# Staggered SBUF placement for the output phase, with gaps between memory regions and token pairs interleaved in the turned merge operand

A Trainium2 kernel in raw Bass, reviewed for correctness before it was run.

## The reference

~~~python
import math
import jax, jax.numpy as jnp
from jax import lax
import numpy as np
D_MODEL = 2048
BATCH = 1
SEQ = 512
DEPTH = 1
A_HEADS = 8
A_HEAD_DIM = 64
A_V_DIM = 2 * A_HEAD_DIM
A_WIDTH = A_HEADS * A_V_DIM
B_HEADS = 8
B_Q_LORA = 512
B_KV_LORA = 512
B_NOPE = 128
B_ROPE = 64
B_V_DIM = 128
B_WIDTH = B_HEADS * B_V_DIM
N_BRANCH = 2
ROPE_THETA = 10000.0
NORM_EPS = 1e-6
SUBLN_EPS = 1e-5
Q_BLOCK = 128
A_Q_COLS = A_HEADS * 2 * A_HEAD_DIM
A_K_COLS = A_HEADS * 2 * A_HEAD_DIM
A_V_COLS = A_WIDTH
A_G_COLS = A_WIDTH
B_CQ_COLS = B_Q_LORA
B_CKV_COLS = B_KV_LORA
B_KR_COLS = B_ROPE
B_G_COLS = B_WIDTH
MERGE_COLS = N_BRANCH * D_MODEL
_SIZES = [A_Q_COLS, A_K_COLS, A_V_COLS, A_G_COLS, B_CQ_COLS, B_CKV_COLS, B_KR_COLS, B_G_COLS, MERGE_COLS]
IN_COLS = sum(_SIZES)
SPLIT_POINTS = [int(v) for v in np.cumsum(_SIZES)[:-1]]
kernel_name = "hybrid_diffattn_mla_gated_encoder"
def _rmsnorm(x, g, eps=NORM_EPS):
    xf = x.astype(jnp.float32)
    y = xf * lax.rsqrt(jnp.mean(xf * xf, axis=-1, keepdims=True) + eps)
    return y.astype(x.dtype) * g
def _lambda_init(layer_idx):
    return 0.8 - 0.6 * math.exp(-0.3 * layer_idx)
def _alibi_slopes(n_heads):
    return jnp.asarray([2.0 ** (-8.0 * (h + 1) / n_heads) for h in range(n_heads)], dtype=jnp.float32)
def _rope_cos_sin(pos):
    half = B_ROPE // 2
    inv = ROPE_THETA ** (-jnp.arange(half, dtype=jnp.float32) / half)
    ang = pos.astype(jnp.float32)[..., None] * inv
    return jnp.cos(ang), jnp.sin(ang)
def _apply_rope(t, cos, sin):
    half = t.shape[-1] // 2
    t1 = t[..., :half].astype(jnp.float32)
    t2 = t[..., half:].astype(jnp.float32)
    out = jnp.concatenate([t1 * cos - t2 * sin, t1 * sin + t2 * cos], axis=-1)
    return out.astype(t.dtype)
def _to_blocks(t):
    b, s = t.shape[0], t.shape[1]
    nb = s // Q_BLOCK
    return t.reshape(b, nb, Q_BLOCK, *t.shape[2:]).swapaxes(0, 1)
def _from_blocks(t):
    nb, b = t.shape[0], t.shape[1]
    return t.swapaxes(0, 1).reshape(b, nb * Q_BLOCK, *t.shape[3:])
def _diff_attention(q1, q2, k1, k2, v, pos_f, lam, slopes):
    scale = A_HEAD_DIM ** -0.5
    def one_block(args):
        qb1, qb2, pb = args
        dist = jnp.abs(pb[:, :, None] - pos_f[:, None, :])
        bias = -slopes[None, :, None, None] * dist[:, None]
        s1 = jnp.einsum('bqhd,bkhd->bhqk', qb1, k1).astype(jnp.float32) * scale + bias
        s2 = jnp.einsum('bqhd,bkhd->bhqk', qb2, k2).astype(jnp.float32) * scale + bias
        p = jax.nn.softmax(s1, axis=-1) - lam * jax.nn.softmax(s2, axis=-1)
        return jnp.einsum('bhqk,bkhe->bqhe', p.astype(v.dtype), v)
    out = lax.map(one_block, (_to_blocks(q1), _to_blocks(q2), _to_blocks(pos_f)))
    return _from_blocks(out)
def _mla_attention(q_nope, q_rope, k_nope, k_rope, v):
    scale = (B_NOPE + B_ROPE) ** -0.5
    def one_block(args):
        qn, qr = args
        s = (jnp.einsum('bqhd,bkhd->bhqk', qn, k_nope)
             + jnp.einsum('bqhr,bkr->bhqk', qr, k_rope)).astype(jnp.float32) * scale
        p = jax.nn.softmax(s, axis=-1)
        return jnp.einsum('bhqk,bkhe->bqhe', p.astype(v.dtype), v)
    out = lax.map(one_block, (_to_blocks(q_nope), _to_blocks(q_rope)))
    return _from_blocks(out)
def setup_inputs(seed: int = 0) -> dict:
    key = jax.random.key(seed)
    ks = jax.random.split(key, 20)
    f32 = jnp.float32
    nrm = lambda k, shape, fan_in: jax.random.normal(k, shape, f32) * (fan_in ** -0.5)
    gain = lambda k, shape: 1.0 + 0.02 * jax.random.normal(k, shape, f32)
    x = jax.random.normal(ks[0], (BATCH, SEQ, D_MODEL), f32)
    offsets = jax.random.randint(ks[1], (BATCH, 1), 0, 1024, dtype=jnp.int32)
    positions = (jnp.arange(SEQ, dtype=jnp.int32)[None, :] + offsets).astype(jnp.int32)
    return {
        "x": x,
        "positions": positions,
        "norm_g": gain(ks[2], (DEPTH, D_MODEL)),
        "w_in": nrm(ks[3], (DEPTH, D_MODEL, IN_COLS), D_MODEL),
        "lam_q1": 0.1 * jax.random.normal(ks[4], (DEPTH, A_HEAD_DIM), f32),
        "lam_k1": 0.1 * jax.random.normal(ks[5], (DEPTH, A_HEAD_DIM), f32),
        "lam_q2": 0.1 * jax.random.normal(ks[6], (DEPTH, A_HEAD_DIM), f32),
        "lam_k2": 0.1 * jax.random.normal(ks[7], (DEPTH, A_HEAD_DIM), f32),
        "a_subln_g": gain(ks[8], (DEPTH, A_V_DIM)),
        "w_oa": nrm(ks[9], (DEPTH, A_WIDTH, D_MODEL), A_WIDTH),
        "q_norm_g": gain(ks[10], (DEPTH, B_Q_LORA)),
        "w_uq": nrm(ks[11], (DEPTH, B_Q_LORA, B_HEADS * (B_NOPE + B_ROPE)), B_Q_LORA),
        "kv_norm_g": gain(ks[12], (DEPTH, B_KV_LORA)),
        "w_ukv": nrm(ks[13], (DEPTH, B_KV_LORA, B_HEADS * (B_NOPE + B_V_DIM)), B_KV_LORA),
        "w_ob": nrm(ks[14], (DEPTH, B_WIDTH, D_MODEL), B_WIDTH),
        "w_out": nrm(ks[15], (DEPTH, D_MODEL, D_MODEL), D_MODEL),
        "final_g": gain(ks[16], (D_MODEL,)),
    }
def reference(x, positions, norm_g, w_in, lam_q1, lam_k1, lam_q2, lam_k2, a_subln_g, w_oa,
              q_norm_g, w_uq, kv_norm_g, w_ukv, w_ob, w_out, final_g):
    b, s, _ = x.shape
    pos_f = positions.astype(jnp.float32)
    slopes = _alibi_slopes(A_HEADS)
    cos, sin = _rope_cos_sin(positions)
    for layer in range(DEPTH):
        lam_init = _lambda_init(layer)
        h = _rmsnorm(x, norm_g[layer])
        proj = h @ w_in[layer]
        aq, ak, av, ag, cq, ckv, kr, bg, mg = jnp.split(proj, SPLIT_POINTS, axis=-1)
        aq = aq.reshape(b, s, A_HEADS, 2, A_HEAD_DIM)
        ak = ak.reshape(b, s, A_HEADS, 2, A_HEAD_DIM)
        av = av.reshape(b, s, A_HEADS, A_V_DIM)
        lam = (jnp.exp(jnp.sum(lam_q1[layer].astype(jnp.float32) * lam_k1[layer].astype(jnp.float32)))
               - jnp.exp(jnp.sum(lam_q2[layer].astype(jnp.float32) * lam_k2[layer].astype(jnp.float32)))
               + lam_init)
        oa = _diff_attention(aq[..., 0, :], aq[..., 1, :], ak[..., 0, :], ak[..., 1, :], av,
                             pos_f, lam, slopes)
        oa = _rmsnorm(oa, a_subln_g[layer], SUBLN_EPS) * (1.0 - lam_init)
        ya = (oa.reshape(b, s, A_WIDTH) * jax.nn.silu(ag)) @ w_oa[layer]
        q = (_rmsnorm(cq, q_norm_g[layer]) @ w_uq[layer]).reshape(b, s, B_HEADS, B_NOPE + B_ROPE)
        kv = (_rmsnorm(ckv, kv_norm_g[layer]) @ w_ukv[layer]).reshape(b, s, B_HEADS, B_NOPE + B_V_DIM)
        q_nope, q_rope = q[..., :B_NOPE], q[..., B_NOPE:]
        k_nope, vb = kv[..., :B_NOPE], kv[..., B_NOPE:]
        q_rope = _apply_rope(q_rope, cos[:, :, None, :], sin[:, :, None, :])
        k_rope = _apply_rope(kr, cos, sin)
        ob = _mla_attention(q_nope, q_rope, k_nope, k_rope, vb)
        yb = (ob.reshape(b, s, B_WIDTH) * jax.nn.silu(bg)) @ w_ob[layer]
        ga, gb = jnp.split(mg, 2, axis=-1)
        merged = jax.nn.sigmoid(ga) * ya + jax.nn.sigmoid(gb) * yb
        x = x + merged @ w_out[layer]
    return _rmsnorm(x, final_g)
_drawn_inputs = setup_inputs
def setup_inputs(seed=0):
    import zlib
    import numpy as np
    out = dict(_drawn_inputs(seed))
    spreads = {}
    factors = {'norm_g': 5.261,
     'lam_k1': 6.959,
     'lam_q2': 7.335,
     'lam_k2': 2.81,
     'a_subln_g': 8.0,
     'q_norm_g': 8.0,
     'kv_norm_g': 8.0,
     'final_g': 2.904}
    for name, (base, spread) in spreads.items():
        noise = np.random.default_rng([zlib.crc32(name.encode()), seed]).standard_normal(out[name].shape)
        drawn = base * np.exp(spread * noise) if base else spread * noise
        out[name] = __import__('jax').numpy.asarray(drawn.astype(out[name].dtype))
    for name, factor in factors.items():
        out[name] = (out[name] * factor).astype(out[name].dtype)
    return out
~~~

## The kernel before

This version passed the check below.

Parts that the change does not touch are left out, as marked.

~~~python
import math
from collections import namedtuple
from contextlib import ExitStack
import concourse.bass as bass
from concourse import mybir
F32 = mybir.dt.float32
F32R = mybir.dt.float32r
I32 = mybir.dt.int32
ALU = mybir.AluOpType
ACT = mybir.ActivationFunctionType
AX_X = mybir.AxisListType.X
P = 128
SEQ, D_MODEL = 512, 2048
TOK = SEQ // P
KT = D_MODEL // P
HEADS = 8
A_DIM, B_NOPE, B_ROPE = 64, 128, 64
LORA = 512
LT = LORA // P
AQ, AK, AV, AG = 0, 1024, 2048, 3072
CQ, CKV, KR, BG, MG = 4096, 4608, 5120, 5184, 6208
A_SCALE = A_DIM ** -0.5
B_SCALE = (B_NOPE + B_ROPE) ** -0.5
LAM_INIT = 0.8 - 0.6 * math.exp(-0.3 * 0)
SLOPE0, SLOPE_RATIO = 2.0 ** (-8.0 / HEADS), 2.0 ** (-8.0 / HEADS)
NORM_EPS, SUBLN_EPS = 1e-6, 1e-5
SLOTS = 4
AHEAD = 2
A_STEPS, C_STEPS, B_STEPS = 6, 8, 4
A_READS = 3
A_READ0 = HEADS * A_READS
C0 = HEADS * A_STEPS
KR_STEP, VB_STEP = 2, 4
C_TURN_AT = (4, 4, 5, 5, 8, 9, 10, 11)
C_TURN_BANK = (2, 3, 4, 5, 2, 3, 2, 3)
VB_COPIES = 2 * 4
B_READS = 3
B_READ0 = A_READ0 + 1
B0 = C0 + C_STEPS
Y0 = B0 + B_STEPS * HEADS - 2
Y_UNITS = [(0, 0), (1, 0), (0, 1), (1, 1), (2, 0), (2, 1), (3, 0), (3, 1)]
U_STEPS = 4
Y_STEPS = U_STEPS * len(Y_UNITS)
Y_END = Y0 + Y_STEPS
TURN_AT = {13: (0, 1), 14: (2, 3), 17: (4, 5), 18: (6, 7), 25: (8, 9), 26: (10, 11)}
TURN_OUT = (12, 13, 14, 15)
GATED_AT = {2: (8, 9), 3: (12,), 4: (10, 11, 13), 5: (14, 15)}
HALF_T, HALF_K = SEQ // 2, KT // 2
M_GROUPS, GROUP = 5, 1024
OUT_G = M_GROUPS
M_RAW, M_HI = 6, 3
OWN_RAW = 4
V_SPLIT = 4
PASSES = [("V0", 0, range(V_SPLIT)), ("V", 0, range(V_SPLIT, HALF_K)), ("V1", 0, range(V_SPLIT))]
PASSES += [(kind, g, range(HALF_K)) for g in range(M_GROUPS) for kind in ("X", "Y")]
L_STEPS = KT // 4
OUT_PASSES = [("C", OUT_G, range(L_STEPS)), ("X", OUT_G, range(HALF_K)), ("Y", OUT_G, range(HALF_K)),
              ("L", OUT_G, range(L_STEPS))]
MID = 512
class MergeStep:
    def __init__(self, n, kind, g, i, first, final, n_sums):
        self.n, self.kind, self.g, self.k = n, kind, g, i
        self.hi = n % M_HI
        self.first, self.final = first, final
        self.sums = n_sums
        self.parts = 3 if kind == "X" else 4
def merge_steps():
    steps, n_sums = [], 0
    for kind, g, ks in PASSES + OUT_PASSES:
        for i in ks:
            n_sums += kind in ("X", "Y")
            steps.append(MergeStep(len(steps), kind, g, i, i == ks[0], i == ks[-1], n_sums))
    n_merge = len(steps) - sum(len(ks) for _, _, ks in OUT_PASSES)
    turn = [0] * M_RAW
    free = [0] * OWN_RAW + [HALF_K + V_SPLIT] * (M_RAW - OWN_RAW)
    for st in steps:
        if st.n == n_merge:
            free = [0] * OWN_RAW + [n_merge + L_STEPS] * (M_RAW - OWN_RAW)
        shared = HALF_K + V_SPLIT <= st.n < n_merge - M_RAW or n_merge + L_STEPS <= st.n < len(steps) - L_STEPS
        slots = range(M_RAW if shared else OWN_RAW)
        if st.n == len(steps) - L_STEPS - 1:
            slots = range(OWN_RAW, M_RAW)
        st.raw = min(slots, key=lambda slot: free[slot])
        turn[st.raw] += 1
        st.landed, st.free_at = 32 * turn[st.raw], free[st.raw]
        free[st.raw] = st.n + 1
        if st.n >= n_merge:
            st.hi = (st.n - n_merge) % M_HI
    steps[-1].hi = M_HI
    return steps, n_merge
MERGE, N_MERGE = merge_steps()
OUT0, N_ALL = N_MERGE, len(MERGE)
MID_SPLIT, MID_END = OUT0 + L_STEPS + HALF_K, OUT0 + L_STEPS + 2 * HALF_K
V_STEPS = HALF_K + V_SPLIT
V_HALF = HALF_K - 1
def end_of(kind, g):
    return max(st.n for st in MERGE if st.kind == kind and st.g == g) + 1
FIRST_END = [end_of("X", g) for g in range(M_GROUPS + 1)]
SECOND_END = [end_of("Y", g) for g in range(M_GROUPS + 1)]
SHARED_END = max(st.n for st in MERGE[:N_MERGE] if st.raw >= OWN_RAW) + 1
LATE_AT = (N_MERGE - 3, N_MERGE - 2)
LOW_FIRST = [V_STEPS + i for i in range(4)] + SECOND_END[:M_GROUPS - 1]
LOW_FIRST += [OUT0 + L_STEPS + i for i in range(3)] + [MID_SPLIT]
assert SHARED_END < LATE_AT[0]
UNIT_PAIR = [0, 1, 2, 3, 4, 5, 6, 7, 4, 5, 6, 7, 0, 1, 2, 3]
UNIT_BANK = [2, 3, 4, 5, 6, 7, 4, 5, 6, 7, 4, 5, 6, 7, 4, 5]
EARLY_UNITS = 6
TURN_X_AT = {0: (6,), 1: (7,), 2: (8, 9, 10, 11), 3: (12, 13, 14, 15)}
RAW_AT, SUMS_AT, S12_LO_AT, S34_LO_AT = 4, 5, 6, 7
S12_HI_AT, S34_HI_AT, STORE_A21_AT = 5, 6, 4
C_SQUARE_AT, C_SCALE_AT, C_VAR_AT = (8, 9, 12, 13), (11, 12, 15, 16), (10, 14)
# ... lines 112 to 114 left out
GATED_ORDER = [head for step in sorted(GATED_AT) for head in GATED_AT[step]]
HALVED = (0, 3)
def his_by(n):
    return n + 1 + sum(s <= n for s in HALVED)
WARM_UP, WARM_UP_TURN = 20, 2
ROUND_1 = 1.5 * 2.0 ** 23
ROUND_2048 = 1.5 * 2.0 ** 34
PI_DOWN = 3.1415925
FINAL_STORES = [(1, "last", slice(3 * SEQ, 4 * SEQ)), (2, "start", slice(0, MID))]
X_PARTS = [(0, slice(0, D_MODEL // 2)), (0, slice(D_MODEL // 2, D_MODEL)), (1, slice(0, D_MODEL // 2)),
           (1, slice(D_MODEL // 2, D_MODEL)), (2, slice(0, D_MODEL)), (3, slice(0, D_MODEL))]
X_SPLIT = 2
X_HOME = [2, 3, 0, 1]
HALF_PIECE = SEQ
class Piece:
    def __init__(self, first, loop=0, stride=0):
        self.first = first
        self.slot = first % SLOTS
        self.n = loop * stride + first
        self.turn = loop * (stride // SLOTS) + first // SLOTS
    def after(self, k):
        return self.n + (k + 1)
Place = namedtuple("Place", "hi lo a21 a22 s12_raw s12_lo s12_hi s34_raw s34_lo s34_hi duos turn")
class Head:
    def __init__(self, h, base, loop=0):
        self.h, self.base, self.loop = h, base, loop
        self.own = (base // A_STEPS) % 2
    def piece(self, s):
        return Piece(self.base + s, self.loop, 2 * A_STEPS)
def pair_of_heads(i):
    return Head(i * 2 + 2, 2 * A_STEPS, i), Head(i * 2 + 3, 3 * A_STEPS, i)
def hybrid_encoder(nc, x, positions, norm_g, w_in, lam_q1, lam_k1, lam_q2, lam_k2, a_subln_g, w_oa,
                   q_norm_g, w_uq, kv_norm_g, w_ukv, w_ob, w_out, final_g, consts, out):
    ctx = ExitStack()
    with ctx:
        KB = 1024
        base = (nc.sbuf_base + 2 * KB - 1) // (2 * KB) * (2 * KB)
        def at(name, kb, shape, dt=F32):
            return nc.alloc_sbuf_tensor_at(name, shape, dt, offset=base + int(kb * KB))
        def sem(name):
            return ctx.enter_context(nc.semaphore(name))
        h_hi = at("h_hi", 0, [P, KT, SEQ], F32R)
        h_lo = at("h_lo", 32, [P, KT, SEQ], F32R)
        h_raw = at("h_raw", 32, [P, KT, SEQ])
        spare = at("spare", 0, [P, KT, SEQ])
        h_raw1 = at("h_raw1", 144, [P, KT, HALF_T])
        m_raw = at("m_raw", 64, [P, OWN_RAW, 4 * SEQ])
        m_lo = at("m_lo", 64, [P, OWN_RAW, 4 * SEQ], F32R)
        square_junk = at("square_junk", 96, [P, D_MODEL])
        s12_raw = at("s12_raw", 96, [P, HALF_K, 2, HALF_T])
        s12_lo = at("s12_lo", 96, [P, HALF_K, 2, HALF_T], F32R)
        s12_hi = at("s12_hi", 112, [P, HALF_K, 2, HALF_T], F32R)
        x_tok_in = at("x_tok_in", 128, [P, TOK, D_MODEL])
        s34_hi = at("s34_hi", 128, [P, HALF_K, 2, HALF_T], F32R)
# ... lines 169 to 173 left out
        s34_raw = at("s34_raw", 184, [P, HALF_K, 2, HALF_T])
        s34_lo = at("s34_lo", 184, [P, HALF_K, 2, HALF_T], F32R)
        post_z = at("post_z", 200, [P, 2 * SEQ])
        gated = at("gated", 64, [P, 2 * HEADS * SEQ])
        c_tok = at("c_tok", 80, [P, 2, TOK, SEQ])
        dist = at("dist", 88, [P, TOK, SEQ])
        w_raw = at("w_raw", 96, [P, SLOTS, 1024])
        w_lo = at("w_lo", 96, [P, SLOTS, 1024], F32R)
        w_hi = at("w_hi", 112, [P, SLOTS, 1024], F32R)
        c_hi = at("c_hi", 128, [P, 2 * LT, SEQ], F32R)
        rope_n = at("rope_n", 128, [P, SEQ])
        c_lo = at("c_lo", 144, [P, 2 * LT, SEQ], F32R)
        ga_hi = at("ga_hi", 0, [P, HEADS, SEQ], F32R)
        ga_lo = at("ga_lo", 16, [P, HEADS, SEQ], F32R)
        merged = at("merged", 32, [P, 2, TOK, SEQ])
        sig = at("sig", 48, [P, 2, TOK, SEQ])
        mg_lo = at("mg_lo", 64, [P, KT, SEQ], F32R)
        mg_hi = at("mg_hi", 128, [P, KT, SEQ], F32R)
        gb_hl = at("gb_hl", 160, [P, HEADS, 2, SEQ], F32R)
        part = at("part", 192, [P, TOK, SEQ])
        o_raw = at("o_raw", 0, [P, OWN_RAW, 4 * SEQ])
        o_lo = at("o_lo", 0, [P, OWN_RAW, 4 * SEQ], F32R)
        o_spare = at("o_spare", 128, [P, KT, SEQ])
        o_spare2 = at("o_spare2", 64, [P, KT, SEQ])
        o_hi = [at(f"o_hi{i}", kb, [P, 4 * SEQ], F32R) for i, kb in enumerate((48, 120, 112, 176))]
        o_a21 = at("o_a21", 192, [P, HALF_K, HALF_T])
        o_a22 = at("o_a22", 56, [P, HALF_K, HALF_T])
        o_s12_raw = at("o_s12_raw", 96, [P, HALF_K, 2, HALF_T])
        o_s12_lo = at("o_s12_lo", 96, [P, HALF_K, 2, HALF_T], F32R)
        o_s12_hi = at("o_s12_hi", 160, [P, HALF_K, 2, HALF_T], F32R)
        o_s34_raw = at("o_s34_raw", 176, [P, HALF_K, 2, HALF_T])
        o_s34_lo = at("o_s34_lo", 176, [P, HALF_K, 2, HALF_T], F32R)
        o_s34_hi = at("o_s34_hi", 32, [P, HALF_K, 2, HALF_T], F32R)
        o_p1 = at("o_p1", 192, [P, 2, SEQ])
        o_u2 = at("o_u2", 196, [P, 2, SEQ])
        o_w = at("o_w", 56, [P, 2, SEQ])
        o_x = at("o_x", 60, [P, 2, SEQ])
        o_keep = at("o_keep", 200, [P, 2, SEQ])
        o_junk = at("o_junk", 200, [P, 2 * SEQ])
        mid = at("mid", 160, [P, TOK, 2 * SEQ])
        start = at("start", 96, [P, TOK, SEQ])
        start_y = at("start_y", 104, [P, TOK, SEQ])
        last_x = at("last_x", 32, [P, TOK, SEQ])
        fg = at("fg", 40, [P, D_MODEL])
        kr_sum = at("kr_sum", 160, [P, SEQ])
        q_hl = at("q_hl", 160, [P, 2, SEQ], F32R)
        k_hl = at("k_hl", 164, [P, 2, SEQ], F32R)
        qa = at("qa", 160, [P, 2, SEQ], F32R)
        ka = at("ka", 164, [P, 2, SEQ], F32R)
        ka_lo = at("ka_lo", 198, [P, 2, SEQ], F32R)
        vT = at("vT", 168, [P, SEQ])
        vT_lo = at("vT_lo", 168, [P, SEQ], F32R)
# ... lines 226 to 233 left out
        vb_keep = at("vb_keep", 182, [P, TOK, SEQ])
        oT = at("oT", 190, [P, SEQ])
        eg = at("eg", 192, [P, SEQ])
        cos_t = at("cos_t", 194, [P, SEQ])
        sin_t = at("sin_t", 196, [P, SEQ])
        kr_hi = at("kr_hi", 198, [P, SEQ], F32R)
        kr_lo = at("kr_lo", 200, [P, SEQ], F32R)
        qr_hl = at("qr_hl", 202, [P, SEQ], F32R)
        v_raw = at("v_raw", 202, [P, TOK, P])
        ones_sq = at("ones_sq", 204, [P, P], F32R)
        cst = at("cst", 204.5, [P, P + 2])
        small = at("small", 205.03125, [P, 160])
        pos_i = at("pos_i", 182, [P, SEQ], I32)
        pos_f = at("pos_f", 184, [P, SEQ])
        lam_in = at("lam_in", 186, [P, 6, A_DIM])
        assert base + 206 * KB - 336 <= nc.sbuf_usable_end
        ident = cst[:, 0:P]
        inv_freq, rope_sign = cst[:, P:P + 1], cst[:, P + 1:P + 2]
        g_in = small[:, 0:KT]
        g_q, g_kv = small[:, 16:20], small[:, 20:24]
        g_sub = small[:, 24:25]
        lam = small[:, 25:26]
        ones = small[:, 26:27]
        mhalf = small[:, 27:31]
        pos_q = small[:, 31:35]
        x_ss, x_var, x_rstd = small[:, 35:39], small[:, 39:43], small[:, 43:47]
        mx, nm = small[:, 47:55], small[:, 55:63]
        sums, rs = small[:, 63:71], small[:, 71:79]
        c_ss, c_var, c_rstd = small[:, 99:107], small[:, 107:115], small[:, 139:147]
        f_ss = small[:, 99:115]
        f_sum, f_var, f_rstd = small[:, 115:119], small[:, 119:123], small[:, 123:127]
# ... lines 265 to 271 left out
        duo = [ctx.enter_context(nc.psum_tensor(f"duo{i}", [P, 2 * SEQ], F32)) for i in range(4)]
        bank = [duo[i // 2][:, (i % 2) * SEQ:(i % 2 + 1) * SEQ] for i in range(8)]
        h_place = Place(h_hi, h_lo, h_raw1[:, 0:HALF_K, :], h_raw1[:, HALF_K:KT, :], s12_raw, s12_lo, s12_hi,
                        s34_raw, s34_lo, s34_hi, duo, 0)
        mg_place = Place(mg_hi, mg_lo, o_a21, o_a22, o_s12_raw, o_s12_lo, o_s12_hi, o_s34_raw, o_s34_lo, o_s34_hi,
                         [duo[2], duo[3], duo[0], duo[1]], 1)
        def place_of(g):
            return mg_place if g == OUT_G else h_place
        c_d = nc.dram_tensor("compressed", (SEQ, 2 * LORA), F32, kind="Internal").ap()
        v_d = nc.dram_tensor("values", (SEQ, HEADS * P), F32, kind="Internal").ap()
        a21_d = nc.dram_tensor("h_part", (P, HALF_K * HALF_T), F32, kind="Internal").ap()
        start_d = nc.dram_tensor("start_columns", (SEQ, MID), F32, kind="Internal").ap()
        sig_d = nc.dram_tensor("gates", (SEQ, 2 * D_MODEL), F32, kind="Internal").ap()
        ACC = bank[0:2]
        SC = bank[2:6]
        TR = bank[6]
        OB = bank[7]
# ... lines 289 to 292 left out
        g_in_in, gains_in, lambdas_in = sem("g_in_in"), sem("gains_in"), sem("lambdas_in")
        x_in = [sem(f"x_in{i}") for i in range(len(X_PARTS))]
        pos_in, cst_in = sem("pos_in"), sem("cst_in")
        ones_set = sem("ones_set")
# ... lines 297 to 359 left out
        LOW, HIGH = slice(0, 64), slice(64, P)
        BH = HEADS
        def b_banks(pair):
            return (ACC[1], ACC[0]) if pair[1] == LOW else (ACC[0], ACC[1])
        LAST_PAIR = (HEADS // 2 - 1, HIGH)
# ... lines 365 to 374 left out
        def lo_of(st, p0, p1):
            if st.n >= OUT0:
                return blocks(o_lo, mg_hi, mg_lo, st, p0, p1)
            return blocks(m_lo, h_hi, h_lo, st, p0, p1)
        def hi_of(st, p0, p1):
            own = o_hi[st.hi] if st.n >= OUT0 else m_hi[:, st.hi, :]
            return own[:, p0 * SEQ:p1 * SEQ].rearrange("p (a b) -> p a b", b=HALF_T)
        L_BANK = [6, 7, 0, 1]
        def y_bank(u, t):
            return bank[t % 2] if u == 0 else bank[4 * (u % 2) + t]
        def turn_bank(kt):
            return bank[kt] if kt < 4 else bank[4 + kt % 4]
        def group_cols(g, half):
# ... lines 388 to 390 left out
        def _(sp):
# ... lines 392 to 582 left out
            for t in range(TOK):
                for n, part_name, cols in FINAL_STORES:
                    sp.wait_ge(scaled_v, t * 2 + n)
                    part_of = {"last": last_x, "start": start}[part_name]
                    sp.dma_start(out[0, t * P:(t + 1) * P, cols], part_of[:, t, :]).then_inc(stored, 16)
            sp.wait_ge(stored, 16 * TOK * (len(FINAL_STORES) + 1))
        @block.gpsimd
        def _(pool):
# ... lines 591 to 596 left out
            def rsqrt(dst, src, ready, n, done):
                pool.wait_ge(ready, n)
                pool.tensor_tensor(dst, src, mhalf[:, 0:src.shape[1]], ALU.pow).then_inc(done, 1)
            for t in range(TOK):
                rsqrt(x_rstd[:, t:t + 1], x_var[:, t:t + 1], x_var_ready, t + 1, x_rstd_ready)
# ... lines 602 to 623 left out
        def _(act):
            def split_hi(piece, cols=2 * HALF_PIECE):
                act.wait_ge(landed[piece.slot], (piece.turn + 1) * 32)
                act.activation(w_hi[:, piece.slot, 0:cols], w_raw[:, piece.slot, 0:cols], ACT.Copy
                               ).then_inc(hi_ready, 1)
# ... lines 629 to 701 left out
            def merge_hi(n):
# ... lines 703 to 715 left out
                elif n >= M_HI:
                    act.wait_ge(m_used, n - (M_HI - 1))
                act.activation(hi_of(st, 0, st.parts), raw_of(st, 0, st.parts), ACT.Copy).then_inc(m_hi_ready, 1)
            def half_hi(n, half):
                st = MERGE[n]
# ... lines 721 to 733 left out
            def late_hi(j, place=h_place):
# ... lines 735 to 741 left out
                ks = slice(4 * j, 4 * j + 4)
                act.activation(place.hi[:, ks, HALF_T:SEQ], whole[:, ks, HALF_T:SEQ], ACT.Copy).then_inc(late_hi_ready, 1)
            def s12_hi_of(j, place=h_place):
                act.wait_ge(s2_ready, 2 * place.turn + j + 1)
                ks = slice(4 * j, 4 * j + 4)
                act.activation(place.s12_hi[:, ks, :, :], place.s12_raw[:, ks, :, :], ACT.Copy).then_inc(s12_hi_ready, 1)
            def s34_hi_of(j, place=h_place):
                act.wait_ge(s3_ready, 2 * place.turn + j + 1)
                act.wait_ge(s4_ready, 2 * place.turn + j + 1)
                if place.turn:
                    act.wait_ge(m_turned, KT)
                ks = slice(4 * j, 4 * j + 4)
                act.activation(place.s34_hi[:, ks, :, :], place.s34_raw[:, ks, :, :], ACT.Copy).then_inc(s34_hi_ready, 1)
            def store_a21(place=h_place):
                act.wait_ge(h_raw_ready, 4 * 2 * (place.turn + 1))
                if place.turn:
                    act.wait_ge(a21_moved, 32)
# ... lines 759 to 800 left out
            def keep_start(t):
# ... lines 802 to 805 left out
                if t >= 2:
                    act.wait_ge(start_out[t % 2], 16)
                act.activation(o_keep[:, t % 2, :], bank[t][:, :], ACT.Copy).then_inc(v_kept, 1)
                act.wait_ge(v_kept, TOK + VB_COPIES + t + 1)
                act.dma_start(start_d[t * P:(t + 1) * P, :], o_keep[:, t % 2, :]).then_inc(start_out[t % 2], 16)
            def keep_p2(g):
# ... lines 812 to 816 left out
                act.activation(post_z[:, :], duo[0][:, :], ACT.Copy).then_inc(p2_ready, 1)
            def block_out(buf, g, low, right, done):
                cols = group_cols(g, right) if g else slice(right * SEQ, (right + 1) * SEQ)
                act.dma_start((sig_d if g else v_d)[low * HALF_T:(low + 1) * HALF_T, cols].rearrange(
# ... lines 821 to 1020 left out
            def b_step(s, h, pair, cur, prev):
                H = h + BH
# ... lines 1023 to 1085 left out
            def merged_hi(kt):
                act.wait_ge(m_turned, kt + 1)
                act.activation(mg_hi[:, kt, :], turn_bank(kt)[:, :], ACT.Copy).then_inc(mg_hi_ready, 1)
            for s in range(Y_STEPS):
                if s >= Y_STEPS - AHEAD:
# ... lines 1091 to 1156 left out
        def _(dve):
# ... lines 1158 to 1298 left out
            def late_lo(j, place=h_place):
                whole = o_spare2 if place.turn else h_raw
                ks = slice(4 * j, 4 * j + 4)
                dve.wait_ge(late_hi_ready, 2 * place.turn + j + 1)
                dve.tensor_tensor(place.lo[:, ks, HALF_T:SEQ], whole[:, ks, HALF_T:SEQ],
                                  place.hi[:, ks, HALF_T:SEQ].bitcast(F32), ALU.subtract).then_inc(late_lo_ready, 1)
            def whole_of(j, place=h_place):
                if place.turn:
# ... lines 1307 to 1310 left out
                else:
                    dve.wait_ge(h_lo_ready, len(UNIT_PAIR))
                ks = slice(4 * j, 4 * j + 4)
                low = slice(HALF_K + 4 * j, HALF_K + 4 * j + 4)
# ... lines 1315 to 1332 left out
            def s12_lo_of(j, place=h_place):
                dve.wait_ge(s12_hi_ready, 2 * place.turn + j + 1)
                dve.wait_ge(s4_ready, 2 * place.turn + j + 1)
                ks = slice(4 * j, 4 * j + 4)
                dve.tensor_tensor(place.s12_lo[:, ks, :, :], place.s12_raw[:, ks, :, :], place.s12_hi[:, ks, :, :].bitcast(F32),
                                  ALU.subtract).then_inc(s12_lo_ready, 1)
            def s34_lo_of(j, place=h_place):
                dve.wait_ge(s34_hi_ready, 2 * place.turn + j + 1)
                ks = slice(4 * j, 4 * j + 4)
                dve.tensor_tensor(place.s34_lo[:, ks, :, :], place.s34_raw[:, ks, :, :], place.s34_hi[:, ks, :, :].bitcast(F32),
# ... lines 1343 to 1384 left out
            def out_u2_w():
# ... lines 1386 to 1389 left out
                dve.wait_ge(u2_ready, OUT_G + 1)
                dve.tensor_tensor(o_w[:, :, :], oc, o_u2[:, :, :], ALU.add).then_inc(w_ready, 1)
            def out_u3_c22():
                dve.wait_ge(b_full, 2 * OUT_G + 2)
                dve.wait_ge(w_ready, OUT_G + 1)
                dve.tensor_tensor(o_u2[:, :, :], ob, o_u2[:, :, :], ALU.add)
                dve.tensor_tensor(o_x[:, :, :], ob, o_w[:, :, :], ALU.add).then_inc(c22_ready, 1)
            def out_c12():
                dve.wait_ge(c_full, OUT_G + 1)
                dve.wait_ge(c22_ready, OUT_G + 1)
                dve.tensor_tensor(o_w[:, :, :], oc, o_w[:, :, :], ALU.add).then_inc(c12_ready, 1)
            def out_c21_c11():
                dve.wait_ge(m_used, MID_END)
# ... lines 1403 to 1623 left out
            def b_step(s, h, pair, cur, prev):
                H = h + BH
# ... lines 1626 to 1687 left out
            def gate_y(u, t):
# ... lines 1689 to 1693 left out
                if t == 0:
                    dve.wait_ge(sig_in[u % 2], 16 * (u // 2 + 1))
                    if branch == 0 and cb >= 2:
                        dve.wait_ge(m_turned, 4 * (cb - 1))
                    if branch and cb:
                        dve.wait_ge(merged_ready, TOK * cb)
                dst = merged[:, cb % 2, t, :] if branch == 0 else part[:, t, :]
                dve.tensor_tensor(dst, y_bank(u, t)[:, :], sig[:, u % 2, t, :], ALU.mult).then_inc(y_read, 1)
            def add_y(u, t):
                cb, branch = Y_UNITS[u]
# ... lines 1704 to 1796 left out
            def add_x(t):
                dve.wait_ge(chunk_done, (TOK - 1) + t + 1)
                dve.wait_ge(last_in, 16)
                dve.tensor_tensor(last_x[:, t, :], bank[L_BANK[t]][:, :], last_x[:, t, :], ALU.add).then_inc(x_added, 1)
            def variance(t):
                dve.wait_ge(f_squared, 2 * TOK + t + 1)
# ... lines 1803 to 1815 left out
        def _(pe):
            def three(dst, lhs_hi, lhs_lo, rhs_hi, rhs_lo, start, stop):
                pe.matmul(dst, lhs_hi, rhs_hi, start=start, stop=False)
                pe.matmul(dst, lhs_hi, rhs_lo, start=False, stop=False)
                return pe.matmul(dst, lhs_lo, rhs_hi, start=False, stop=stop)
            def tile(piece, c0, width=P):
                return w_hi[:, piece.slot, c0:c0 + width], w_lo[:, piece.slot, c0:c0 + width]
            def project(piece, dst, half, halves, rhs_hi, rhs_lo, k0, midway=None):
                pe.wait_ge(lo_ready, piece.after(0))
                for k in range(8):
# ... lines 1826 to 1843 left out
            def scores_b(h, t, prev):
                H = h + BH
# ... lines 1846 to 1858 left out
                pe.matmul(dst, qr_hl[:, q], kr_lo[:, :], start=False, stop=True).then_inc(scored, 1)
            def turn(src, dst, done):
                for k in range(TOK):
                    last = pe.transpose(dst[:, k * P:(k + 1) * P], src[:, k * P:(k + 1) * P], ident)
                last.then_inc(done, 1)
            def turn_p_a(head, t):
                pe.wait_ge(p_ready, tile_no(head, t))
                if t:
                    pe.wait_ge(pt_lo_ready, tile_no(head, t) - 1)
                elif not isinstance(head, int) or head > 0:
                    pe.wait_ge(o_normed, head)
                turn(e[:, t % 2, 0, :], TR, p_turned)
            def turn_p_b(head, t):
                pe.wait_ge(p_ready, tile_no(head, t))
                turn(e_b[:, t % 2, :], SC[t], p_turned)
            def pv(head, pair, in_a=False):
                if in_a and pair == 0 and (not isinstance(head, int) or head > 0):
                    pe.wait_ge(o_copied, head)
                pe.wait_ge(pt_lo_ready, tile_no(head, 2 * pair + 1))
                pe.wait_ge(v_lo_ready, head + 1)
                for k in range(TOK):
                    last = three(OB[:, pair * 2 * P:(pair + 1) * 2 * P], v_hl[:, 0, k, :], v_hl[:, 1, k, :],
                                 pt[:, 0, k, :], pt[:, 1, k, :], k == 0, k == TOK - 1)
                last.then_inc(pv_done, 1)
# ... lines 1883 to 1887 left out
            def turn_unit(i, t):
                for j in range(2):
                    k = 2 * UNIT_PAIR[i] + j
                    c = j * HALF_T + (t % 2) * P
                    last = pe.transpose(bank[UNIT_BANK[i]][:, c:c + P], x_tok_in[:, X_HOME[t], k * P:(k + 1) * P], ident)
                return last
            def turn_whole(i):
# ... lines 1895 to 1900 left out
            for _ in range(WARM_UP):
                pe.matmul(bank[0][:, 0:P], ident, ident, start=True, stop=True)
            pe.wait_ge(x_normed, 1)
            for i in range(EARLY_UNITS):
                turn_unit(i, 0)
            for _ in range(WARM_UP_TURN):
                pe.matmul(bank[0][:, 0:P], ident, ident, start=True, stop=True)
            for i in range(EARLY_UNITS):
                pe.wait_ge(x_normed, 2 if i < HALF_K // 2 else 3)
                turn_unit(i, 1).then_inc(x_turned, 1)
            def block_of(place, which, k, j):
                if which in ("S1", "S2", "S3", "S4"):
                    i = int(which[1]) - 1
                    c = slice(j * P, (j + 1) * P)
                    high, low = ((place.s12_hi, place.s12_lo), (place.s34_hi, place.s34_lo))[i // 2]
                    return high[:, k, i % 2, c], low[:, k, i % 2, c]
                k0, t0 = {"A11": (0, 0), "A12": (HALF_K, 0), "A22": (HALF_K, HALF_T)}[which]
                c = slice(t0 + j * P, t0 + (j + 1) * P)
                return place.hi[:, k0 + k, c], place.lo[:, k0 + k, c]
            def product(st, duo_no, which, part_no):
                place = place_of(st.g)
                dst = place.duos["ABCD".index(duo_no)]
                w_high, w_low = hi_of(st, part_no, part_no + 1), lo_of(st, part_no, part_no + 1)
                for j in range(2):
                    hi, lo = block_of(place, which, st.k, j)
                    last = three(dst[:, j * SEQ:(j + 1) * SEQ], hi, lo, w_high, w_low, st.first, st.final)
                return last
            def start_columns(st):
                if st.k < KT // 4 - 1:
                    pe.wait_ge(mg_lo_ready, 4 * st.k + 4)
                else:
                    pe.wait_ge(mg_lo_ready, KT)
                for t in range(TOK):
                    if st.first:
                        pe.wait_ge(y_read, TOK * 6 + t + 1)
                    q = slice(t * P, (t + 1) * P)
                    for j in range(4):
                        kt = 4 * st.k + j
                        last = three(bank[t][:, :], mg_hi[:, kt, q], mg_lo[:, kt, q], hi_of(st, j, j + 1),
                                     lo_of(st, j, j + 1), kt == 0, kt == KT - 1)
                    if st.final and t < TOK - 1:
                        last.then_inc(chunk_done, 1)
                return last
            def values(st, half):
                i = st.k
                if half == 0:
                    pe.wait_ge(h_lo_ready, i + 1)
                    first_k, last_k = 0, KT - 1
                else:
                    if st.n == V_SPLIT:
                        pe.wait_ge(h_lo_ready, len(UNIT_PAIR))
                    first_k, last_k = 2 * V_SPLIT, 2 * V_SPLIT - 1
                for j in range(2):
                    k = 2 * i + j
# ... lines 1955 to 1958 left out
                    for t in (2 * half, 2 * half + 1):
# ... lines 1960 to 1962 left out
                        for c in range(2):
                            if st.n == 0 and j == 0 and t == 0:
                                pe.wait_ge(m_lo_first, c + 1)
                            w_high, w_low = hi_of(st, 2 * j + c, 2 * j + c + 1), lo_of(st, 2 * j + c, 2 * j + c + 1)
                            last = three(bank[2 * t + c][:, :], h_hi[:, k, q], h_lo[:, k, q], w_high, w_low,
                                         k == first_k, k == last_k)
                return last
            def merge_product(n):
# ... lines 1971 to 1986 left out
                if st.kind == "X":
                    if (g == 0 or middle) and k % 4 == 0:
                        pe.wait_ge(s12_lo_ready, 2 * place_of(g).turn + k // 4 + 1)
                    def p1():
                        if st.first and g and not middle:
# ... lines 1992 to 2025 left out
                else:
                    if (g == 0 or middle) and k % 4 == 0:
                        pe.wait_ge(s34_lo_ready, 2 * place_of(g).turn + k // 4 + 1)
                    def p4():
                        if st.first and middle:
# ... lines 2031 to 2181 left out
            def up(piece, c0, dst, which, stride=2 * P):
                for k in range(LT):
                    hi, lo = tile(piece, k * stride + c0)
                    last = three(dst[:, :], hi, lo, c_hi[:, which * LT + k, :], c_lo[:, which * LT + k, :],
                                 k == 0, k == LT - 1)
                return last
            def b_extras(s, h, pair, cur, prev):
                H = h + BH
# ... lines 2190 to 2238 left out
            def y_block(u, i, t, halves):
                branch = Y_UNITS[u][1]
                g_hi, g_lo = (ga_hi, ga_lo) if branch == 0 else (gb_hl[:, :, 0, :], gb_hl[:, :, 1, :])
                q = slice(t * P, (t + 1) * P)
                for k in range(2):
                    hi, lo = tile(Piece(Y0 + U_STEPS * u + i), k * SEQ, SEQ)
                    kt = 2 * i + k
                    last = three(y_bank(u, t)[:, :], g_hi[:, kt, q], g_lo[:, kt, q], hi, lo, kt == 0, kt == HEADS - 1)
                if i == U_STEPS - 1 and t < TOK - 1:
                    last.then_inc(y_done, 1)
                return last
            def turn_merged(kt):
                cb, c = kt // 4, kt % 4
                pe.wait_ge(merged_ready, TOK * (cb + 1))
                for t in range(TOK):
                    last = pe.transpose(turn_bank(kt)[:, t * P:(t + 1) * P], merged[:, cb % 2, t, c * P:(c + 1) * P], ident)
                last.then_inc(m_turned, 1)
            pe.wait_ge(acc_read, last_h * B_READS + B_READ0 + 2)
            for s in range(U_STEPS):
                pe.wait_ge(ga_lo_ready, s + 1)
                for i in (2 * (s % 2), 2 * (s % 2) + 1):
                    pe.wait_ge(lo_ready, Piece(Y0 + i).after(0))
                    for t in (2 * (s // 2), 2 * (s // 2) + 1):
                        if s == 0 and t == 1 and i == 0:
                            pe.wait_ge(acc_read, last_h * B_READS + B_READ0 + 3)
                        if s == 2 and i == 0:
                            pe.wait_ge(y_read, t - 1)
                        last = y_block(0, i, t, 2)
                        if t == TOK - 1:
                            last.then_inc(used, 1)
                if s < 2:
# ... lines 2270 to 2282 left out
                            pe.wait_ge(y_read, TOK)
                        if u in (3, 6):
                            pe.wait_ge(y_read, TOK * (u - 2) + t + 1)
                        if u in (4, 5, 7):
                            pe.wait_ge(mg_lo_ready, {4: 0, 5: 4, 7: 8}[u] + t + 1)
                    last = y_block(u, i, t, 4)
                last.then_inc(used, 1)
                for kt in TURN_AT.get(s, ()):
                    turn_merged(kt)
            for n in range(OUT0, MID_END):
                merge_product(n).then_inc(m_used, 1)
                if n == OUT0:
                    for kt in TURN_OUT:
                        turn_merged(kt)
            for t in range(TOK):
                q = slice(t * P, (t + 1) * P)
                if t == 0:
                    pe.wait_ge(c22_ready, OUT_G + 1)
                if t == 2:
                    pe.wait_ge(c12_ready, OUT_G + 1)
                    pe.wait_ge(late_lo_ready, 4)
                for n in range(MID_END, N_ALL):
                    st = MERGE[n]
                    if t == 0:
                        pe.wait_ge(m_lo_ready, n + 1)
                    for j in range(4):
                        kt = 4 * st.k + j
                        last = three(bank[L_BANK[t]][:, :], mg_hi[:, kt, q], mg_lo[:, kt, q], hi_of(st, j, j + 1),
                                     lo_of(st, j, j + 1), kt == 0, kt == KT - 1)
                last.then_inc(chunk_done, 1)
_INS = ['x', 'positions', 'norm_g', 'w_in', 'lam_q1', 'lam_k1', 'lam_q2', 'lam_k2', 'a_subln_g', 'w_oa',
        'q_norm_g', 'w_uq', 'kv_norm_g', 'w_ukv', 'w_ob', 'w_out', 'final_g']
def kernel(**inputs):
    import numpy as _np
    import concourse.bacc as _bacc
    from concourse import mybir as _mybir
    from concourse.bass_utils import run_bass_kernel_spmd as _run
    consts = _np.zeros((P, P + 2), _np.float32)
    consts[:, 0:P] = _np.eye(P)
    half = B_ROPE // 2
    for m in range(P):
        consts[m, P] = 10000.0 ** (-(m % half) / half)
        consts[m, P + 1] = -1.0 if m % B_ROPE < half else 1.0
    nc = _bacc.Bacc("TRN2", target_bir_lowering=False, num_devices=1)
    arrays, args = {}, []
    for name, a in [(n, inputs[n]) for n in _INS] + [("consts", consts)]:
        a = _np.ascontiguousarray(a)
        arrays[f"in_{name}_dram"] = a
        args.append(nc.dram_tensor(f"in_{name}_dram", a.shape, _mybir.dt.from_np(a.dtype), kind="ExternalInput").ap())
    args.append(nc.dram_tensor("out_0_dram", (1, SEQ, D_MODEL), _mybir.dt.float32, kind="ExternalOutput").ap())
# ... lines 2333 to 2336 left out
~~~

## The change

The change controls where the output projection's stationary and moving operands fall within a 512-byte address window of SBUF. It rounds the base to 512 bytes, leaves a 512-byte gap at the 32, 64 and 128 KB edges, and moves some of the `o_*` buffers and `sig` by small offsets that the gaps absorb. The turned merged activations are stored with the two token tiles of each half interleaved, and the matmuls read their tile back with a step of two. Arithmetic, schedule and semaphores are meant to stay as they were.

~~~diff
--- before.py
+++ after.py
@@ -45,8 +45,11 @@
 TURN_AT = {13: (0, 1), 14: (2, 3), 17: (4, 5), 18: (6, 7), 25: (8, 9), 26: (10, 11)}
 TURN_OUT = (12, 13, 14, 15)
 GATED_AT = {2: (8, 9), 3: (12,), 4: (10, 11, 13), 5: (14, 15)}
 HALF_T, HALF_K = SEQ // 2, KT // 2
+BANKS, ROOM_AT, MOVED_BY = 512, (32, 64, 128), 64
+def of_pair(columns, j):
+    return columns.rearrange("p (c j) -> p j c", j=2)[:, j]
 M_GROUPS, GROUP = 5, 1024
 OUT_G = M_GROUPS
 M_RAW, M_HI = 6, 3
 OWN_RAW = 4
@@ -147,11 +150,12 @@
                    q_norm_g, w_uq, kv_norm_g, w_ukv, w_ob, w_out, final_g, consts, out):
     ctx = ExitStack()
     with ctx:
         KB = 1024
-        base = (nc.sbuf_base + 2 * KB - 1) // (2 * KB) * (2 * KB)
-        def at(name, kb, shape, dt=F32):
-            return nc.alloc_sbuf_tensor_at(name, shape, dt, offset=base + int(kb * KB))
+        base = (nc.sbuf_base + BANKS - 1) // BANKS * BANKS
+        def at(name, kb, shape, dt=F32, off=0):
+            room = BANKS * sum(kb >= edge for edge in ROOM_AT)
+            return nc.alloc_sbuf_tensor_at(name, shape, dt, offset=base + int(kb * KB) + room + off)
         def sem(name):
             return ctx.enter_context(nc.semaphore(name))
         h_hi = at("h_hi", 0, [P, KT, SEQ], F32R)
         h_lo = at("h_lo", 32, [P, KT, SEQ], F32R)
@@ -185,30 +189,31 @@
         c_lo = at("c_lo", 144, [P, 2 * LT, SEQ], F32R)
         ga_hi = at("ga_hi", 0, [P, HEADS, SEQ], F32R)
         ga_lo = at("ga_lo", 16, [P, HEADS, SEQ], F32R)
         merged = at("merged", 32, [P, 2, TOK, SEQ])
-        sig = at("sig", 48, [P, 2, TOK, SEQ])
+        sig = at("sig", 48, [P, 2, TOK, SEQ], off=2 * MOVED_BY)
         mg_lo = at("mg_lo", 64, [P, KT, SEQ], F32R)
         mg_hi = at("mg_hi", 128, [P, KT, SEQ], F32R)
         gb_hl = at("gb_hl", 160, [P, HEADS, 2, SEQ], F32R)
         part = at("part", 192, [P, TOK, SEQ])
-        o_raw = at("o_raw", 0, [P, OWN_RAW, 4 * SEQ])
-        o_lo = at("o_lo", 0, [P, OWN_RAW, 4 * SEQ], F32R)
+        o_raw = at("o_raw", 0, [P, OWN_RAW, 4 * SEQ], off=MOVED_BY)
+        o_lo = at("o_lo", 0, [P, OWN_RAW, 4 * SEQ], F32R, MOVED_BY)
         o_spare = at("o_spare", 128, [P, KT, SEQ])
         o_spare2 = at("o_spare2", 64, [P, KT, SEQ])
-        o_hi = [at(f"o_hi{i}", kb, [P, 4 * SEQ], F32R) for i, kb in enumerate((48, 120, 112, 176))]
+        o_hi = [at(f"o_hi{i}", kb, [P, 4 * SEQ], F32R, off)
+                for i, (kb, off) in enumerate(((48, MOVED_BY), (120, MOVED_BY + 32), (112, MOVED_BY - 32), (176, 0)))]
         o_a21 = at("o_a21", 192, [P, HALF_K, HALF_T])
-        o_a22 = at("o_a22", 56, [P, HALF_K, HALF_T])
+        o_a22 = at("o_a22", 56, [P, HALF_K, HALF_T], off=MOVED_BY)
         o_s12_raw = at("o_s12_raw", 96, [P, HALF_K, 2, HALF_T])
         o_s12_lo = at("o_s12_lo", 96, [P, HALF_K, 2, HALF_T], F32R)
         o_s12_hi = at("o_s12_hi", 160, [P, HALF_K, 2, HALF_T], F32R)
         o_s34_raw = at("o_s34_raw", 176, [P, HALF_K, 2, HALF_T])
         o_s34_lo = at("o_s34_lo", 176, [P, HALF_K, 2, HALF_T], F32R)
         o_s34_hi = at("o_s34_hi", 32, [P, HALF_K, 2, HALF_T], F32R)
         o_p1 = at("o_p1", 192, [P, 2, SEQ])
         o_u2 = at("o_u2", 196, [P, 2, SEQ])
-        o_w = at("o_w", 56, [P, 2, SEQ])
-        o_x = at("o_x", 60, [P, 2, SEQ])
+        o_w = at("o_w", 56, [P, 2, SEQ], off=MOVED_BY)
+        o_x = at("o_x", 60, [P, 2, SEQ], off=MOVED_BY)
         o_keep = at("o_keep", 200, [P, 2, SEQ])
         o_junk = at("o_junk", 200, [P, 2 * SEQ])
         mid = at("mid", 160, [P, TOK, 2 * SEQ])
         start = at("start", 96, [P, TOK, SEQ])
@@ -245,9 +250,9 @@
         small = at("small", 205.03125, [P, 160])
         pos_i = at("pos_i", 182, [P, SEQ], I32)
         pos_f = at("pos_f", 184, [P, SEQ])
         lam_in = at("lam_in", 186, [P, 6, A_DIM])
-        assert base + 206 * KB - 336 <= nc.sbuf_usable_end
+        assert base + 206 * KB + len(ROOM_AT) * BANKS - 336 <= nc.sbuf_usable_end
         ident = cst[:, 0:P]
         inv_freq, rope_sign = cst[:, P:P + 1], cst[:, P + 1:P + 2]
         g_in = small[:, 0:KT]
         g_q, g_kv = small[:, 16:20], small[:, 20:24]
@@ -1912,10 +1917,15 @@
                 if which in ("S1", "S2", "S3", "S4"):
                     i = int(which[1]) - 1
                     c = slice(j * P, (j + 1) * P)
                     high, low = ((place.s12_hi, place.s12_lo), (place.s34_hi, place.s34_lo))[i // 2]
+                    if place.turn:
+                        return of_pair(high[:, k, i % 2, :], j), of_pair(low[:, k, i % 2, :], j)
                     return high[:, k, i % 2, c], low[:, k, i % 2, c]
                 k0, t0 = {"A11": (0, 0), "A12": (HALF_K, 0), "A22": (HALF_K, HALF_T)}[which]
+                if place.turn:
+                    half = slice(t0, t0 + HALF_T)
+                    return of_pair(place.hi[:, k0 + k, half], j), of_pair(place.lo[:, k0 + k, half], j)
                 c = slice(t0 + j * P, t0 + (j + 1) * P)
                 return place.hi[:, k0 + k, c], place.lo[:, k0 + k, c]
             def product(st, duo_no, which, part_no):
                 place = place_of(st.g)
@@ -1924,20 +1934,22 @@
                 for j in range(2):
                     hi, lo = block_of(place, which, st.k, j)
                     last = three(dst[:, j * SEQ:(j + 1) * SEQ], hi, lo, w_high, w_low, st.first, st.final)
                 return last
+            def merged_tile(kt, t):
+                half = slice(t // 2 * HALF_T, (t // 2 + 1) * HALF_T)
+                return of_pair(mg_hi[:, kt, half], t % 2), of_pair(mg_lo[:, kt, half], t % 2)
             def start_columns(st):
                 if st.k < KT // 4 - 1:
                     pe.wait_ge(mg_lo_ready, 4 * st.k + 4)
                 else:
                     pe.wait_ge(mg_lo_ready, KT)
                 for t in range(TOK):
                     if st.first:
                         pe.wait_ge(y_read, TOK * 6 + t + 1)
-                    q = slice(t * P, (t + 1) * P)
                     for j in range(4):
                         kt = 4 * st.k + j
-                        last = three(bank[t][:, :], mg_hi[:, kt, q], mg_lo[:, kt, q], hi_of(st, j, j + 1),
+                        last = three(bank[t][:, :], *merged_tile(kt, t), hi_of(st, j, j + 1),
                                      lo_of(st, j, j + 1), kt == 0, kt == KT - 1)
                     if st.final and t < TOK - 1:
                         last.then_inc(chunk_done, 1)
                 return last
@@ -2250,9 +2262,10 @@
             def turn_merged(kt):
                 cb, c = kt // 4, kt % 4
                 pe.wait_ge(merged_ready, TOK * (cb + 1))
                 for t in range(TOK):
-                    last = pe.transpose(turn_bank(kt)[:, t * P:(t + 1) * P], merged[:, cb % 2, t, c * P:(c + 1) * P], ident)
+                    half = slice(t // 2 * HALF_T, (t // 2 + 1) * HALF_T)
+                    last = pe.transpose(of_pair(turn_bank(kt)[:, half], t % 2), merged[:, cb % 2, t, c * P:(c + 1) * P], ident)
                 last.then_inc(m_turned, 1)
             pe.wait_ge(acc_read, last_h * B_READS + B_READ0 + 2)
             for s in range(U_STEPS):
                 pe.wait_ge(ga_lo_ready, s + 1)
@@ -2294,9 +2307,8 @@
                 if n == OUT0:
                     for kt in TURN_OUT:
                         turn_merged(kt)
             for t in range(TOK):
-                q = slice(t * P, (t + 1) * P)
                 if t == 0:
                     pe.wait_ge(c22_ready, OUT_G + 1)
                 if t == 2:
                     pe.wait_ge(c12_ready, OUT_G + 1)
@@ -2306,9 +2318,9 @@
                     if t == 0:
                         pe.wait_ge(m_lo_ready, n + 1)
                     for j in range(4):
                         kt = 4 * st.k + j
-                        last = three(bank[L_BANK[t]][:, :], mg_hi[:, kt, q], mg_lo[:, kt, q], hi_of(st, j, j + 1),
+                        last = three(bank[L_BANK[t]][:, :], *merged_tile(kt, t), hi_of(st, j, j + 1),
                                      lo_of(st, j, j + 1), kt == 0, kt == KT - 1)
                 last.then_inc(chunk_done, 1)
 _INS = ['x', 'positions', 'norm_g', 'w_in', 'lam_q1', 'lam_k1', 'lam_q2', 'lam_k2', 'a_subln_g', 'w_oa',
         'q_norm_g', 'w_uq', 'kv_norm_g', 'w_ukv', 'w_ob', 'w_out', 'final_g']
~~~

## The check

The check is the build for the chip, then a run in the instruction-level simulator with its race detector on. The run must end, and the outputs must be finite and agree with the reference within bounds. The ways it can end:

A. it passes
B. a data race: two accesses to the same memory (SBUF, PSUM or DRAM) that nothing orders, a PSUM bank conflict among them
C. a semaphore race: a wait that different increments can meet, or an increment or clear that is not ordered with a wait and can change what the wait sees
D. deadlock or hang: instructions wait on each other for ever, whether the build finds the cycle, the simulator stops, or the run times out
E. NaN or inf turns up in an output or on the way
F. wrong values: finite, but they differ from the reference by more than the check allows
G. a read of memory that was never written or still holds another tile's data, or an access out of bounds
H. the build refuses the kernel: no space, an operand or instruction that the hardware rules do not allow, or a check of the builder such as low-precision accumulation
I. the chip stops the program with an error

## The review, before the run

**Token order.** `turn_merged` writes tile `t` through `of_pair(turn_bank(kt)[:, half], t % 2)`. Column `2c + t%2` of half `t//2` therefore holds row `c` of tile `t`.
- `merged_tile` uses the same half and parity.
- `block_of` takes the 256 columns of a quarter and then parity `j`, only where `place.turn` is set. That is `mg_place` alone, so `h_place` keeps plain slices.
- The sums S1 to S4, the hi/lo splits and the A21 trip through DRAM act column by column. Both halves carry the same permutation, so they stay consistent.
- Output rows remain natural tokens, so `add_x` and the stores need no change. All visible PE readers of the turned activations in `mg_hi`/`mg_lo` are converted.

**Operands.** The pair view is `[128, 128]` with step 2, inside one bank or one row. The transposes are fp32, so the paired-slot hazard that the Trainium skill's PSUM page gives for 1- and 2-byte transposes does not apply. The stationary F32R step of 2 is new. The TensorE page allows strided weight columns for fast weight load but gives no F32R rule, so a small doubt remains.

**Straddling an edge.** Every visible tensor that starts below 32, 64 or 128 KB ends at or before that edge: `h_hi` 0–32, `sig` 48–64, `gated` 64–96, `w_hi` 112–128. Aliases such as `spare`/`h_hi`, `o_spare`/`mg_hi` and `o_spare2`/`mg_lo` start at the same KB with no offset, so they still coincide.

**Moved ends.** Each spill fits the 512-byte gap.
- `o_raw` ends 64 bytes past 32 KB.
- `sig` ends 128 bytes past 64 KB, and `o_a22` and `o_x` end 64 bytes past it.
- `o_hi[1]` ends 96 bytes past 128 KB.

**Sig against the output buffers.** `o_hi[0]` covers 48K+64 to 56K+64. Slot 1 of `sig` starts at 56K+128, so `o_hi[0]` still meets slot 0 only. `o_a22` starts at 56K+64. It also meets the last 64 bytes of slot 0, which unit 6 reads before unit 7 reads slot 1. Writers trail `sig` by 64 bytes, so a wait that freed the old chunk covers the new overlap.

**w_hi against o_hi.** The last four Y pieces are 114 to 117, in slots 2, 3, 0 and 1. `o_hi[1]` (120K+96) lies on slots 2 and 3 and never touches 0 or 1. `o_hi[2]` ends at 120K+32, so it enters slot 2, whose piece 114 is used before 116 and 117. It stops short of `o_hi[1]`.

**PSUM and semaphores.** No increment or wait count changes. `turn_merged` still fills the same bank with four transposes and one `m_turned`. `merged_hi` still waits `m_turned, kt + 1` and copies the whole row. In the last pass, `t < 2` reads the first half only, and `t == 2` still waits `late_lo_ready, 4`.

**Space.** Rounding to 512 can return 1536 bytes, which is exactly three gaps. If the old base was 2 KB and `sbuf_base` is at most 512, the end address does not move. The assert guards this, but `sbuf_base` is not shown.

**Least trusted place.** `o_raw` moves 64 bytes forward over `ga_hi`/`ga_lo`, which do not move. Slot 0 now covers 16 columns of `ga_hi` head 4, slot 1 enters `ga_lo` head 0, and slot 2 enters `ga_lo` head 4.
- If the hidden loads were released per slot inside unit 6, slot 0 after `i == 1`, this would be a race.
- Piece 117 reuses the slot of piece 113, the last of unit 6. If the `o_raw` loads are queued behind the Y weights, all of unit 6 is over by then.
- `merge_hi` for the output appears to start only in the last `AHEAD` Y steps, so an earlier release gains little.

Chances: A 0.74, B 0.12, C 0.01, D 0.01, E 0.01, F 0.03, G 0.02, H 0.05, I 0.01.

Forecast: A

## The result

The version passed the check. It also gave the right result on a Trainium2 chip.

## An earlier try

An earlier version of this change read memory that it had not written, or went out of bounds:

~~~text
RuntimeError: Attempt to read data for sbuf tensor sig_82 (id: 39) accessed memory that's potentially conflicting with
  - o_hi0_91 (line 157, 
~~~

From that version to this one:

~~~diff
--- before.py
+++ after.py
@@ -40,19 +40,19 @@
 Y0 = B0 + B_STEPS * HEADS - 2
 Y_UNITS = [(0, 0), (1, 0), (0, 1), (1, 1), (2, 0), (2, 1), (3, 0), (3, 1)]
 U_STEPS = 4
 Y_STEPS = U_STEPS * len(Y_UNITS)
 Y_END = Y0 + Y_STEPS
 TURN_AT = {13: (0, 1), 14: (2, 3), 17: (4, 5), 18: (6, 7), 25: (8, 9), 26: (10, 11)}
 TURN_OUT = (12, 13, 14, 15)
 GATED_AT = {2: (8, 9), 3: (12,), 4: (10, 11, 13), 5: (14, 15)}
 HALF_T, HALF_K = SEQ // 2, KT // 2
-BANKS, ROOM_AT, MOVED_BY = 512, (32, 64, 128), 160
+BANKS, ROOM_AT, MOVED_BY = 512, (32, 64, 128), 64
 def of_pair(columns, j):
     return columns.rearrange("p (c j) -> p j c", j=2)[:, j]
 M_GROUPS, GROUP = 5, 1024
 OUT_G = M_GROUPS
 M_RAW, M_HI = 6, 3
 OWN_RAW = 4
 V_SPLIT = 4
 PASSES = [("V0", 0, range(V_SPLIT)), ("V", 0, range(V_SPLIT, HALF_K)), ("V1", 0, range(V_SPLIT))]
 PASSES += [(kind, g, range(HALF_K)) for g in range(M_GROUPS) for kind in ("X", "Y")]
@@ -184,28 +184,29 @@
         w_raw = at("w_raw", 96, [P, SLOTS, 1024])
         w_lo = at("w_lo", 96, [P, SLOTS, 1024], F32R)
         w_hi = at("w_hi", 112, [P, SLOTS, 1024], F32R)
         c_hi = at("c_hi", 128, [P, 2 * LT, SEQ], F32R)
         rope_n = at("rope_n", 128, [P, SEQ])
         c_lo = at("c_lo", 144, [P, 2 * LT, SEQ], F32R)
         ga_hi = at("ga_hi", 0, [P, HEADS, SEQ], F32R)
         ga_lo = at("ga_lo", 16, [P, HEADS, SEQ], F32R)
         merged = at("merged", 32, [P, 2, TOK, SEQ])
-        sig = at("sig", 48, [P, 2, TOK, SEQ])
+        sig = at("sig", 48, [P, 2, TOK, SEQ], off=2 * MOVED_BY)
         mg_lo = at("mg_lo", 64, [P, KT, SEQ], F32R)
         mg_hi = at("mg_hi", 128, [P, KT, SEQ], F32R)
         gb_hl = at("gb_hl", 160, [P, HEADS, 2, SEQ], F32R)
         part = at("part", 192, [P, TOK, SEQ])
         o_raw = at("o_raw", 0, [P, OWN_RAW, 4 * SEQ], off=MOVED_BY)
         o_lo = at("o_lo", 0, [P, OWN_RAW, 4 * SEQ], F32R, MOVED_BY)
         o_spare = at("o_spare", 128, [P, KT, SEQ])
         o_spare2 = at("o_spare2", 64, [P, KT, SEQ])
-        o_hi = [at(f"o_hi{i}", kb, [P, 4 * SEQ], F32R, MOVED_BY) for i, kb in enumerate((48, 120, 112, 176))]
+        o_hi = [at(f"o_hi{i}", kb, [P, 4 * SEQ], F32R, off)
+                for i, (kb, off) in enumerate(((48, MOVED_BY), (120, MOVED_BY + 32), (112, MOVED_BY - 32), (176, 0)))]
         o_a21 = at("o_a21", 192, [P, HALF_K, HALF_T])
         o_a22 = at("o_a22", 56, [P, HALF_K, HALF_T], off=MOVED_BY)
         o_s12_raw = at("o_s12_raw", 96, [P, HALF_K, 2, HALF_T])
         o_s12_lo = at("o_s12_lo", 96, [P, HALF_K, 2, HALF_T], F32R)
         o_s12_hi = at("o_s12_hi", 160, [P, HALF_K, 2, HALF_T], F32R)
         o_s34_raw = at("o_s34_raw", 176, [P, HALF_K, 2, HALF_T])
         o_s34_lo = at("o_s34_lo", 176, [P, HALF_K, 2, HALF_T], F32R)
         o_s34_hi = at("o_s34_hi", 32, [P, HALF_K, 2, HALF_T], F32R)
         o_p1 = at("o_p1", 192, [P, 2, SEQ])
~~~

## Which parts matter

Each of these was run through the same check:

- the change without its part at lines 189 to 200 (from `sig = at("sig", 48, [P, 2, TOK, SEQ])`) of the kernel before: passed the check
- the change without its part at lines 209 to 249 (from `o_w = at("o_w", 56, [P, 2, SEQ])`) of the kernel before: read memory that it had not written, or went out of bounds ("RuntimeError: Attempt to read data for sbuf tensor o_hi0_91 (id: 48) accessed memory that's potentially conflicting with /   - o_w_105 (line 157, ")

## Why

**What had to hold.** No semaphore count changes, so the old waits must still cover every pair of buffers that meets in memory. The turned activations must also be read back in the order in which they were written. In what follows addresses are the `kb` values plus `off`; the gap of a region is the same for all its tensors.

**`sig` against `o_hi[0]`: decided by the earlier try.** Each slot of `sig` is TOK × SEQ × 4 bytes = 8 KB.
- In the earlier try `sig` stood at 48K and `o_hi[0]` at 48K+160. `o_hi[0]` then ended at 56K+160, 160 bytes into slot 1, which unit 7 reads through `sig[:, u % 2, t, :]`. The simulator refused a read of `sig_82` because of `o_hi0_91`; the message does not say which slot, but slot 1 is the new overlap.
- Now `off=2 * MOVED_BY` starts slot 1 at 56K+128, and `o_hi[0]` ends at 56K+64. It meets only slot 0, as in the kernel before.

**`o_hi[0]` against `o_w`: decided by a run with a part left out.** Both `o_w` and `o_hi[0]` move by 64, so `o_w` starts at 56K+64, exactly where `o_hi[0]` ends. With the part at lines 209 to 249 taken out, `o_w` fell back to 56K and covered the last 64 bytes of `o_hi[0]`, the final 16 columns of its fourth part. The simulator refused a read of `o_hi0_91` because of `o_w_105`.

The buffer lives that long by the indices. The output steps count C 4, X 8, Y 8, L 4, so the L steps are `OUT0` + 20 to `OUT0` + 23. Step `OUT0` + 21 has `hi` = 21 % 3 = 0 and all four parts. The message does not say which step's read failed.

**Moves that hang together.** Without the part at lines 189 to 200 (`sig`, `o_raw`, `o_lo`, `o_hi`, `o_a22`) the check passed. `o_hi[0]` then ends at 56K and the still-moved `o_w` starts at 56K+64. These moves are therefore not needed for correctness, but once `o_hi[0]` moves, `o_w` must make way, and so must `sig`, as the earlier try showed for a move of 160 bytes (at 64 bytes not run).

**Spills into the gaps.** `ROOM_AT` leaves 512 bytes at 32, 64 and 128 KB.
- `o_raw` passes 32 KB by 64 bytes.
- `sig` passes 64 KB by 128 bytes.
- `o_hi[1]` passes 128 KB by 96 bytes.
- An offset above 512 would have reached the next region (not run).

**`o_hi[2]` and `o_hi[1]` over `w_hi`.** `o_hi[2]` ends at 120K+32 and `o_hi[1]` starts at 120K+96, so they do not meet. Of `w_hi`, `o_hi[1]` meets slots 2 and 3 and neither of the others. `o_hi[2]` reaches 32 bytes into slot 2, whose last piece, 114, is used before 116 and 117 in slots 0 and 1.

**Token order.** `turn_merged` puts row `c` of tile `t` in column 2c + t%2 of half `t//2`. `merged_tile` reads by the same half and parity, and `block_of` does so where `place.turn` is set, which is `mg_place` only. Each half keeps its own tokens, so copies such as `place.hi[:, ks, HALF_T:SEQ]` still move the same set. One reader left on the plain slice would have mixed two tiles (not run). No run leaves this part out, so it rests on the code and on the right outputs.

**What stays open.** Slots 0 to 2 of `o_raw` now each spill 64 bytes into the next head of `ga_hi` or `ga_lo`; slot 3 spills into the gap. The race detector reported nothing there, but the waits of those loads are not printed. The assert on space passed; how much room was left is not shown.

## On a chip

A simulator pass says nothing about what the step-of-two operands cost in time: the PSUM page of the Trainium skill says that non-contiguous PSUM access patterns slow matmuls, and the turns now write every second fp32 column. The values are not in doubt for this version, which gave the right result on a Trainium2 chip; its speed is not shown.

## The review in hindsight

The forecast was right. The step that decided it was "Slot 1 of `sig` starts at 56K+128, so `o_hi[0]` still meets slot 0 only", which is the very pair on which the earlier try failed. The token-order paragraph closed the other half of the change by matching writer and readers.

One real gap remains. The review took `o_hi[0]` to 56K+64 and compared it with `sig`, and it placed `o_a22` and the end of `o_x`, but it never set `o_hi[0]` against `o_w`. The two touch exactly at 56K+64, and the run without the `o_w` move failed there. The line `o_w = at("o_w", 56, [P, 2, SEQ], off=MOVED_BY)` beside the entry `(48, MOVED_BY)` for `o_hi` shows it by one addition. At the least-trusted place, `o_raw` over `ga_hi` and `ga_lo`, the check found no race.

## What to carry to other kernels

When a buffer in a hand-placed layout moves by even a few bytes, write down its new start and end and compare them with every tensor and every slot that the buffer now meets. Waits written for the old boundaries need not cover a new neighbour: 160 bytes into the next slot of `sig`, or 64 bytes under `o_w`, was enough to fail. When data is stored in a new column order, find every reader that picks out one tile and check that it uses the same half and parity as the writer.
